# A change to a kernel

A Trainium2 kernel in Tile. Each change is traced through the code before it is run; then its result is given, and at the end why.

## The inputs

From the reference program:

~~~python
D_MODEL = 1024
BATCH = 1
SEQ = 1024
DEPTH = 1
CHUNK = 64
Q_BLOCK = 128
SB_WIDTH = D_MODEL // 2
SB_HEAD_DIM = 64
SB_HEADS = SB_WIDTH // SB_HEAD_DIM
ML_WIDTH = D_MODEL - SB_WIDTH
ML_HEADS = 4
ML_HEAD_DIM = ML_WIDTH // ML_HEADS
MIX_WIDTH = SB_WIDTH + ML_WIDTH
CONV_WIDTH = 4
IN_SIZES = (SB_WIDTH, SB_WIDTH, SB_WIDTH, 2 * ML_WIDTH, ML_WIDTH, ML_WIDTH, ML_HEADS, ML_HEADS)
IN_WIDTH = 3 * SB_WIDTH + 4 * ML_WIDTH + 2 * ML_HEADS
PEER_HEADS = 8
PEER_NKEYS = 128
PEER_EXPERTS = PEER_NKEYS * PEER_NKEYS
PEER_TOPK = 16
PEER_QDIM = 256
PEER_HALF = PEER_QDIM // 2
PEER_TOKEN_BLOCK = 128
N_MOD = 6
EPS = 1e-6
kernel_name = "hybrid_stickbreak_mlstm_peer_adaln"
_drawn_inputs = setup_inputs
def setup_inputs(seed: int = 0) -> dict:
    key = jax.random.key(seed)
    ks = jax.random.split(key, 20)
    nrm = jax.random.normal
    D = D_MODEL
    return {
        "x": nrm(ks[0], (BATCH, SEQ, D), jnp.float32),
        "c": nrm(ks[1], (BATCH, D), jnp.float32),
        "w_ada": nrm(ks[2], (DEPTH, D, N_MOD * D), jnp.float32) * (0.5 * D ** -0.5),
        "b_ada": nrm(ks[3], (DEPTH, N_MOD * D), jnp.float32) * 0.02,
        "g_norm1": 1.0 + 0.02 * nrm(ks[4], (DEPTH, D), jnp.float32),
        "w_in": nrm(ks[5], (DEPTH, D, IN_WIDTH), jnp.float32) * D ** -0.5,
        "b_igate": 0.1 * nrm(ks[6], (DEPTH, ML_HEADS), jnp.float32),
        "b_fgate": 3.0 + 3.0 * jax.random.uniform(ks[7], (DEPTH, ML_HEADS), jnp.float32),
        "conv_w": nrm(ks[8], (DEPTH, CONV_WIDTH, 2 * ML_WIDTH), jnp.float32) * CONV_WIDTH ** -0.5,
        "g_q_sb": 1.0 + 0.02 * nrm(ks[9], (DEPTH, SB_HEAD_DIM), jnp.float32),
        "g_k_sb": 1.0 + 0.02 * nrm(ks[10], (DEPTH, SB_HEAD_DIM), jnp.float32),
        "g_out_sb": 1.0 + 0.02 * nrm(ks[11], (DEPTH, SB_HEADS, SB_HEAD_DIM), jnp.float32),
        "g_out_ml": 1.0 + 0.02 * nrm(ks[12], (DEPTH, ML_HEADS, ML_HEAD_DIM), jnp.float32),
        "w_out": nrm(ks[13], (DEPTH, MIX_WIDTH, D), jnp.float32) * MIX_WIDTH ** -0.5,
        "g_norm2": 1.0 + 0.02 * nrm(ks[14], (DEPTH, D), jnp.float32),
        "w_q_peer": nrm(ks[15], (DEPTH, D, PEER_HEADS * PEER_QDIM), jnp.float32) * D ** -0.5,
        "sub_keys": nrm(ks[16], (DEPTH, PEER_HEADS, 2, PEER_NKEYS, PEER_HALF), jnp.float32) * PEER_HALF ** -0.5,
        "expert_u": nrm(ks[17], (DEPTH, PEER_EXPERTS, D), jnp.float32) * D ** -0.5,
        "expert_v": nrm(ks[18], (DEPTH, PEER_EXPERTS, D), jnp.float32),
    }
def setup_inputs(seed=0):
    import zlib
    import numpy as np
    out = dict(_drawn_inputs(seed))
    spreads = {}
    factors = {'g_norm1': 4.454,
     'b_igate': 200.0,
     'g_q_sb': 7.626,
     'g_k_sb': 7.393,
     'g_out_sb': 50.415,
     'g_out_ml': 81.545,
     'g_norm2': 15.128}
    for name, (base, spread) in spreads.items():
        noise = np.random.default_rng([zlib.crc32(name.encode()), seed]).standard_normal(out[name].shape)
        drawn = base * np.exp(spread * noise) if base else spread * noise
        out[name] = __import__('jax').numpy.asarray(drawn.astype(out[name].dtype))
    for name, factor in factors.items():
        out[name] = (out[name] * factor).astype(out[name].dtype)
    return out
~~~

## The kernel

This version passes the check below. Parts that the changes do not touch are left out, as marked.

~~~python
from contextlib import ExitStack
from itertools import islice
import concourse.bass as bass
import concourse.tile as tile
from concourse import mybir
from concourse.masks import make_identity
F32 = mybir.dt.float32
F32R = mybir.dt.float32r
BF16 = mybir.dt.bfloat16
I32 = mybir.dt.int32
U32 = mybir.dt.uint32
AF = mybir.ActivationFunctionType
ALU = mybir.AluOpType
AX = mybir.AxisListType
P = 128
S = 1024
D = 1024
# ... lines 18 to 34 stand in the diff
EPS = 1e-6
NEG = -1e30
NSEL = 128
CNT = [16, 8, 5, 4, 3, 2, 2, 2] + [1] * 8
START = [sum(CNT[:r]) for r in range(17)]
NCAND = START[16]
def woven(*parts):
    live = [[g, 0, n] for g, n in parts]
    while live:
        x = min(live, key=lambda x: x[1] / x[2])
        step = next(x[0], live)
        if step is live:
            live.remove(x)
        else:
            x[1] += step or 1
            yield step
def weave(*parts):
    run(woven(*parts))
def chain(*gs):
    for g in gs:
        yield from g
# ... lines 56 to 61 stand in the diff
class Kernel:
    def __init__(self, ctx, tc, a, outs, dbg=None):
        self.ctx, self.tc, self.nc, self.a, self.outs, self.dbg = ctx, tc, tc.nc, a, outs, dbg
    def split(self, src, hi, lo, hi_eng="s", lo_eng="v"):
        nc = self.nc
        if hi_eng == "s":
            nc.scalar.copy(hi, src)
        else:
            nc.vector.tensor_copy(hi, src)
        e = nc.vector if lo_eng == "v" else nc.gpsimd
        e.tensor_sub(lo, src, hi.bitcast(F32))
    def mm3(self, out, sh, sl, mh, ml, start, stop, skip=False):
        mm = self.nc.tensor.matmul
        mm(out, sh, mh, start=start, stop=False, skip_group_check=skip)
        mm(out, sh, ml, start=False, stop=False, skip_group_check=skip)
        mm(out, sl, mh, start=False, stop=stop, skip_group_check=skip)
    def dump(self, name, ap, sl=None):
        if self.dbg and name in self.dbg:
            dst = self.dbg[name]
            self.nc.sync.dma_start(dst if sl is None else dst[sl], ap)
# ... lines 82 to 105 left out
        self.mean64 = c.tile([P, P], F32, name="mean64")
# ... lines 107 to 131 left out
        self.mean1024 = c.tile([P, P], F32, name="mean1024")
        nc.gpsimd.memset(self.mean1024, 1.0 / D)
        self.mod = c.tile([P, 48], F32, name="mod")
        self.mod_q = c.tile([P, 2, 48], F32, name="mod_q")
        self.scol = c.tile([P, KB], F32, name="scol")
        self.scol2 = c.tile([P, KB], F32, name="scol2")
# ... lines 138 to 161 left out
        nc.scalar.activation(t, t, AF.Ln, bias=1.0)
# ... lines 163 to 168 left out
    def rsqrt_wide(self, ms, tag, n=H, pool=None):
        nc, w = self.nc, pool or self.wk
        y = w.tile([P, H], F32, tag="rw_y", name=f"rwy{tag}", bufs=2)[:, :n]
        nc.scalar.activation(y, ms, AF.Ln, bias=self.eps[:, 0:1])
        nc.scalar.activation(y, y, AF.Exp, scale=-0.5)
        t = w.tile([P, H], F32, tag="rw_t", name=f"rwt{tag}", bufs=1)[:, :n]
        nc.scalar.activation(t, y, AF.Square)
        nc.vector.scalar_tensor_tensor(out=t, in0=ms, scalar=self.eps[:, 0:1], in1=t, op0=ALU.add, op1=ALU.mult)
        nc.vector.tensor_scalar(out=t, in0=t, scalar1=-0.5, scalar2=1.5, op0=ALU.mult, op1=ALU.add)
        nc.vector.tensor_mul(y, y, t)
        return y
    def weights(self, src, name, pool=None):
        w = pool or self.wp
        wh = w.tile([P, KB, 128], F32R, tag="wh", name=f"wh{name}", bufs=2)
        wl = w.tile([P, KB, 128], F32R, tag="wl", name=f"wl{name}", bufs=2)
        for q in range(4):
            ks = slice(2 * q, 2 * q + 2)
            wf = w.tile([P, 2, 128], F32, tag="wf", name=f"wf{name}_{q}", bufs=3)
            self.nc.sync.dma_start(wf, src[:, ks])
            self.split(wf, wh[:, ks], wl[:, ks], "s", "g")
        return wh, wl
    def start(self, hp, st):
        nc, a, pp = self.nc, self.a, self.pp
        xs = st.tile([P, KB, S], F32, tag="xs", name="xs")
        self.hh = hp.tile([P, KB, S], F32R, tag="hh", name="hh")
        self.hl = hp.tile([P, KB, S], F32R, tag="hl", name="hl")
# ... lines 195 to 199 left out
                sq = st.tile([P, H], F32, tag="sq", name=f"sqx{f}_{k}", bufs=3)
# ... lines 201 to 222 left out
    def shifted(self, u, shift, hi, lo):
        nc = self.nc
        nc.scalar.activation(hi, u, AF.Identity, bias=shift)
        nc.vector.scalar_tensor_tensor(out=lo, in0=u, scalar=shift, in1=hi.bitcast(F32), op0=ALU.add,
                                       op1=ALU.subtract)
    def feat(self, nb, name, pool=None, tag="mm"):
        wh, wl = self.weights(self.a["w_in"][nb], name, pool)
        for f in range(2):
            fs = slice(f * H, f * H + H)
            ps = self.pp.tile([P, H], F32, tag=tag, name=f"ip{name}_{f}")
            for k in range(KB):
                self.mm3(ps, wh[:, k], wl[:, k], self.hh[:, k, fs], self.hl[:, k, fs], k == 0, k == KB - 1)
# ... lines 235 to 250 stand in the diff
        for isk in (1, 0):
            qk = self.parts("qk"[isk], f"s{p}")
            for f, ps in self.feat(isk * 4 + p, f"{'qk'[isk]}{p}", tag="mm" if p else "Cy"[isk]):
                nm = f"{'qk'[isk]}{p}_{f}"
                sq = w.tile([P, H], F32, tag="sq", name=f"sq{nm}", bufs=1)
                nc.scalar.activation(sq, ps, AF.Square)
                q = w.tile([P, H], F32, tag="kst", name=f"n{nm}", bufs=4)
                nc.scalar.copy(q, ps)
                ms = pp.tile([P, H], F32, tag="mm" if p else "z", name=f"ms{nm}")
# ... lines 260 to 269 left out
    def proj_v(self, nb, name, v, dst):
        nc, w = self.nc, self.wk
        for f, ps in self.feat(nb, name):
            t = w.tile([P, H], F32, tag="kst", name=f"{name}_{f}", bufs=4)
            nc.scalar.copy(t, ps)
            tp = self.pp.tile([P, H], F32, tag="mm", name=f"t{name}_{f}")
            for i in range(4):
                sl = slice(i * P, (i + 1) * P)
                nc.tensor.transpose(tp[:, sl], t[:, sl], self.ident)
# ... lines 279 to 287 stand in the diff
        kv = []
        for isk in (1, 0):
            b = 4 * isk + h
            tail = None
            hi, lo = self.parts("qk"[isk], f"m{h}")
# ... lines 293 to 302 left out
                ca = w.tile([P, H], F32, tag="kst", name=f"cacc{b}_{f}", bufs=4)
# ... lines 304 to 307 left out
                t = w.tile([P, H], F32, tag="kst", name=f"csig{b}_{f}", bufs=4)
# ... lines 309 to 316 left out
        for f, ps in self.feat(24 + h, f"o{h}"):
            o = w.tile([P, H], F32, tag="kst", name=f"o{h}_{f}", bufs=4)
            t = w.tile([P, H], F32, tag="kst", name=f"osig{h}_{f}", bufs=4)
# ... lines 320 to 324 left out
        for f, ps in self.feat(28, "g", pool):
            self.nc.scalar.activation(self.graw[:, f * H : f * H + H], ps[0:36], AF.Identity, bias=self.bif[0:36, 0:1])
    def gates(self):
        nc, w, pp, c = self.nc, self.wk, self.pp, self.cp
        sel = w.tile([4, 4, P], F32, tag="sq", name="sel", bufs=1)
# ... lines 330 to 368 left out
        self.bias = {}
        for T in range(1, NT):
            B = c.tile([P, T, 4], F32, name=f"B{T}")
            pt = tot[:, T - 1]
            if T > 1:
                nc.vector.tensor_tensor(out=B[:, 0 : T - 1], in0=self.bias[T - 1],
                                        in1=pt.unsqueeze(1).to_broadcast([P, T - 1, 4]), op=ALU.add)
            nc.vector.tensor_add(B[:, T - 1], self.ucol[:, T - 1], pt)
            self.bias[T] = B
# ... lines 378 to 384 stand in the diff
        n = width - off
        diag, first, last = j * P >= t0, j == nb - 1, j == 0
        z = [pp.tile([P, H], F32, tag="z", name=f"z{nm}_{e}")[:, :n] for e in range(2)]
        ts = slice(q0 + off, q0 + width)
# ... lines 389 to 402 left out
        nc.scalar.activation(L, L, AF.Ln, bias=1.0)
# ... lines 404 to 407 left out
        mm(Cl, self.tri_r, Lh, start=first, stop=False, skip_group_check=True)
        mm(Cl, self.tri_r, Ll, start=False, stop=True, skip_group_check=True)
        W = new("W", 2)
        nc.vector.tensor_sub(W, zs, Cl)
        if not last:
            mm(Cl, self.cot_r, Lh, start=False, stop=False, skip_group_check=True)
            mm(Cl, self.cot_r, Ll, start=False, stop=True, skip_group_check=True)
# ... lines 415 to 478 stand in the diff
        nc.sync.dma_start(raw, src)
        hi, lo = [w.tile([P, n], F32R, tag=f"q{x}{tag}", name=f"q{x}r{nm}", bufs=2) for x in "hl"]
        self.split(raw, hi, lo, "s", "g")
        return hi, lo
    def stream(self, src, nm, tag):
        nc, w = self.nc, self.ak
        got = {}
        def get(j):
            if j not in got:
                raw = w.tile([P, 2, P], F32, tag="kvr", name=f"kvr{nm}_{j}", bufs=3)
                nc.sync.dma_start(raw, src[:, j])
                got[j] = [w.tile([P, 2, P], F32R, tag=f"k{x}{tag}", name=f"kv{x}{nm}_{j}", bufs=2) for x in "hl"]
                self.split(raw, *got[j], "s", "g")
            hi, lo = got[j]
            return [(hi[:, x], lo[:, x]) for x in range(2)]
# ... lines 494 to 514 stand in the diff
        for j in range(nb):
            off = max(0, j * P - t0)
            live = slice(off, n)
            (kjh, kjl), (vjh, vjl) = kv(j)
# ... lines 519 to 547 left out
        nc.vector.tensor_mul(y, N, d)
        sq = w.tile([P, H], F32, tag="sq", name=f"sqm{nmh}", bufs=1)[:, :n]
        nc.scalar.activation(sq, y, AF.Square)
        ms = pp.tile([P, H], F32, tag="z", name=f"ms{nmh}")[:, :n]
# ... lines 552 to 681 stand in the diff
        ixf = new("ixf", 2, 16)
        v.tensor_copy(ixf, tix)
        i1, i2 = ixf[:, :, 0], ixf[:, :, 1]
        cand = new("cand", NCAND)
# ... lines 686 to 695 left out
        bp = new("bp", 16, dt=U32)
# ... lines 697 to 703 left out
        pos = new("pos", 16, dt=BF16)
# ... lines 705 to 715 left out
        st = new("st", 16, dt=I32)
        v.tensor_single_scalar(st, xi, 63, op=ALU.bitwise_and)
        stf = X
        v.tensor_copy(stf, st)
        e1 = new("e1", 16)
        v.tensor_sub(e1, xs, stf)
# ... lines 722 to 734 stand in the diff
        v.tensor_reduce(out=sm, in_=g, axis=AX.X, op=ALU.add)
        v.reciprocal(sm, sm)
        v.tensor_tensor(out=g, in0=g, in1=sm.to_broadcast([P, nt, 16]), op=ALU.mult)
    def lookup(self, pos, row, op, val, out, nm, w):
# ... lines 739 to 741 left out
        v.tensor_tensor(out=hit, in0=pos.unsqueeze(2).to_broadcast(bc),
                        in1=self.rows[:, row].unsqueeze(1).to_broadcast(bc), op=op)
        big = w.tile(bc, F32, tag="big", name=f"big{nm}_{row}", bufs=1)
        nc.gpsimd.tensor_tensor(out=big, in0=hit, in1=val.unsqueeze(3).to_broadcast(bc), op=ALU.mult)
# ... lines 746 to 786 stand in the diff
        nc.vector.tensor_copy(i1, tp[:, 0:P])
        i2g = wb.tile([P, 2, P], F32, tag="wi2", name=f"wi2_{T}")
# ... lines 789 to 795 stand in the diff
                nm = f"{T}_{hf}_{q}"
                o1 = wb.tile([P, P, 4], BF16, tag="wo1", name=f"wo1_{nm}", bufs=4)
                nc.vector.tensor_tensor(out=o1, in0=self.iota_b, in1=i1[:, ts].unsqueeze(1).to_broadcast([P, P, 4]),
                                        op=ALU.is_equal)
                o2 = wb.tile([P, 4, P], F32, tag="wo2", name=f"wo2_{nm}", bufs=4)
                if q % 8 in ACT_HOT:
                    for t in range(4):
                        nc.scalar.activation(o2[:, t], self.iota, AF.Abs, bias=i2n[:, ts.start + t : ts.start + t + 1])
                    nc.scalar.activation(o2, o2, AF.Relu, scale=-1.0, bias=1.0)
                else:
                    nc.vector.tensor_tensor(out=o2, in0=self.iota.unsqueeze(1).to_broadcast([P, 4, P]),
                                            in1=i2g[:, 0, ts].unsqueeze(2).to_broadcast([P, 4, P]), op=ALU.is_equal)
# ... lines 808 to 819 stand in the diff
        y = dn.tile([P, KB, ND], F32, tag="dy", name="dy", bufs=1)
        held = []
        for b in range(NB):
# ... lines 823 to 829 left out
            vh = dn.tile([P, D], F32R, tag="vh", name=f"vh{b}", bufs=GB + 1)
            vl = dn.tile([P, D], F32R, tag="vl", name=f"vl{b}", bufs=GB + 1)
# ... lines 832 to 842 left out
            g3 = g.rearrange("p (g t) -> p g t", t=TB)
            nc.vector.tensor_mul(g3, g3, wt[:, :, b % BB])
            gh = dn.tile([P, ND], F32R, tag="dgh", name=f"dgh{b}", bufs=GB + 1)
# ... lines 846 to 859 stand in the diff
    def dense_out(self, y, held, first):
        nc = self.nc
        for i in range(KB):
            ds = slice(i * P, (i + 1) * P)
# ... lines 864 to 871 stand in the diff
                    nc.vector.tensor_add(y[:, i, cs], y[:, i, cs], ps)
    def build(self):
        tc, nc, ctx, a = self.tc, self.nc, self.ctx, self.a
        self.consts()
# ... lines 876 to 886 stand in the diff
        self.pp = pool("ps", 2, space=bass.MemoryType.PSUM)
        self.kv = {}
        with ExitStack() as st:
            open_ = lambda n: st.enter_context(tc.tile_pool(name=n, bufs=1, reuse_waits="tile"))
# ... lines 891 to 898 left out
            with tc.tile_pool(name="st", bufs=1, reuse_waits="tile") as self.wk:
                self.start(hp, self.wk)
                self.gates_in(self.wk)
            self.wk = self.ak = open_("wk")
            run(self.proj_sb(0))
# ... lines 904 to 938 stand in the diff
    return np.concatenate([got[1].T, got[0]]).reshape(1, S, D)
def layouts(inputs):
    import numpy as np
    g = {k: np.asarray(v) for k, v in inputs.items()}
    x = g["x"][0]
    def col(v):
        return np.ascontiguousarray(v.reshape(-1, P).T)
# ... lines 946 to 984 left out
    outs = [nc.dram_tensor(f"out_{i}_dram", shape, F32, kind="ExternalOutput").ap() for i, (shape, _) in enumerate(OUTS)]
# ... lines 986 to 989 left out
~~~

## The check

Each version is built for the chip and then run in the instruction-level simulator with its race detector on. The run must end, and the outputs must be finite and agree with the reference within bounds. A version can fail by a data race, a semaphore race, a deadlock, NaN or inf, wrong values, a read of memory that it has not written, or a refusal by the build. The simulator fills memory that was never written with NaN and refuses most reads of bytes that still belong to an earlier tile. Tile gives a tile its slot at its first write; tiles of one tag take their slots in the order in which the code first writes them, while other ready work may be reordered; a deadlock over slots is found when the kernel is built.

## Change 1, to the kernel above

~~~diff
--- before.py
+++ after.py
@@ -18,17 +18,18 @@
 KB = D // P
 H = 512
 NT = S // P
-ND = 640
-TG = ND // P
-NG = NT - TG
-GRP = [(0, 320), (320, 320)]
-SETS = [(0, 5), (5, 3)]
-CUTS = [[(0, 384), (384, 256)], [(0, 384)]]
-UNITS = [(0, 3), (3, 2), (5, 2), (7, 1)]
-CW = 384
+ND = 576
+G = S - ND
+NH = G // P
+HALF = G % P
+ND0 = ND - H
+GRP = [(0, ND // 2), (ND // 2, ND // 2)]
+UNITS = [(0, 4), (4, 2), (6, 2)]
 TB = 32
 BB = 4
 Y_STEP = 2.5
+Y_BY = 500
+G_STEP = 4.0
 ACT_HOT = (1, 3, 5, 7)
 NB = 128
 GB = 2
@@ -56,6 +57,14 @@
 def weighed(g, weight):
     for _ in g:
         yield weight
+def urgent(tc, g, by):
+    end = object()
+    while True:
+        with tc.high_priority(by):
+            step = next(g, end)
+        if step is end:
+            return
+        yield step
 def run(g):
     for _ in g:
         pass
@@ -235,16 +244,15 @@
             yield f, ps
     def parts(self, tag, name):
         w = self.wk
-        return [w.tile([P, ND], F32R, tag=tag + x, name=f"{tag}{x}{name}", bufs=2) for x in "hl"]
+        return [w.tile([P, H], F32R, tag=tag + x, name=f"{tag}{x}{name}", bufs=2) for x in "hl"]
     def keep(self, src, f, parts, kv, q):
         nc = self.nc
-        n = min(H, ND - f * H)
-        es = slice(f * H, f * H + n)
         if kv is not None:
             nc.sync.dma_start(kv[:, 4 * f : 4 * f + 4, 0], src.rearrange("p (i n) -> p i n", n=P))
         elif f:
-            nc.sync.dma_start(q, src[:, n:])
-        self.split(src[:, :n], parts[0][:, es], parts[1][:, es], "s", "g")
+            nc.sync.dma_start(q, src)
+        if not f:
+            self.split(src, parts[0], parts[1], "s", "g")
     def proj_sb(self, p):
         nc, w, pp = self.nc, self.wk, self.pp
         kv = []
@@ -279,9 +287,8 @@
             t = w.tile([P, H], F32, tag="kst", name=f"d{name}_{f}", bufs=4)
             nc.scalar.copy(t, tp)
             nc.sync.dma_start(dst[:, 4 * f : 4 * f + 4, 1], t.rearrange("p (i n) -> p i n", n=P))
-            n = min(H, ND - f * H)
-            es = slice(f * H, f * H + n)
-            self.split(t[:, :n], v[0][:, es], v[1][:, es], "s", "g")
+            if not f:
+                self.split(t, v[0], v[1], "s", "g")
             yield
     def proj_ml(self, h):
         nc, w = self.nc, self.wk
@@ -378,7 +385,7 @@
     def stick_step(self, c, j, k, q, v):
         nc, w, pp = self.nc, self.ak, self.pp
         mm = nc.tensor.matmul
-        t0, width, q0, C, Y, name, own = c
+        t0, width, q0, C, Y, name = c
         nb = (t0 + width) // P
         nm = f"{name}_{j}"
         off = max(0, j * P - t0)
@@ -415,64 +422,41 @@
         nc.scalar.activation(W, W, AF.Exp)
         Wh, Wl = new("Wh", 2, F32R), new("Wl", 2, F32R)
         self.split(W, Wh, Wl, "v", "g")
-        self.mm3(Y[:, :, off:], v[0], v[1], Wh, Wl, first and own, last, True)
+        self.mm3(Y[:, :, off:], v[0], v[1], Wh, Wl, first, last, True)
     def stick(self, p, u):
         nc, w, pp = self.nc, self.ak, self.pp
-        s0, n0 = SETS[u][0] * P, SETS[u][1] * P
-        y = w.tile([P, n0], F32, tag="yo", name=f"ysb{p}_{u}", bufs=1)
-        def open_(t0, n):
-            if u and n == P:
-                CY = pp.tile([P, 2, 2, P], F32, tag="C", name=f"CY{p}_{t0}")
-                return t0, n, t0 - s0, CY[:, 0], CY[:, 1], f"{p}_{t0}", False
-            C, Y = [pp.tile([P, 2, 256], F32, tag=t, name=f"{t}{p}_{t0}")[:, :, :n] for t in "Cy"]
-            return t0, n, t0 - s0, C, Y, f"{p}_{t0}", True
-        def close(c):
-            t0, n, _, _, Y, _, _ = c
+        s0 = u * H
+        y = w.tile([P, H], F32, tag="yo", name=f"ysb{p}_{u}", bufs=1)
+        if u:
+            q = self.load_q(self.qs_d[p], f"s{p}", "", H)
+            kv = self.stream(self.kvs_d[p], f"s{p}", "")
+        else:
+            kh, kl, qh, ql, vh, vl = self.kv["s", p]
+            q = qh, ql
+            kv = lambda j: [(kh[:, j * P : (j + 1) * P], kl[:, j * P : (j + 1) * P]), (vh[:, j], vl[:, j])]
+        runs = []
+        for t0 in (s0 + 256, s0):
+            C, Y = [pp.tile([P, 2, 256], F32, tag=t, name=f"{t}{p}_{t0}") for t in "Cy"]
+            runs.append((t0, 256, t0 - s0, C, Y, f"{p}_{t0}"))
+        for j in range(4 * u + 3, -1, -1):
+            k, v = kv(j)
+            for c in runs:
+                if j * P < c[0] + c[1]:
+                    self.stick_step(c, j, k, q, v)
+                    yield
+        for t0, n, c0, _, Y, _ in runs:
             for e in range(2):
                 es = slice(64 * e, 64 * e + 64)
-                nc.scalar.copy(y[es, t0 - s0 : t0 - s0 + n], Y[es, e])
-        if u:
-            q = self.load_q(self.qs_d[p], f"s{p}", "", S - ND)
-            kv = self.stream(self.kvs_d[p], f"s{p}", "")
-            cs = [open_(896, 128), open_(640, 256)]
-            for j in range(7, -1, -1):
-                k, v = kv(j)
-                for c in cs:
-                    if j * P < c[0] + c[1]:
-                        self.stick_step(c, j, k, q, v)
-                        yield
-            for c in cs:
-                close(c)
-        else:
-            kh, kl, qh, ql, vh, vl = self.kv["s", p]
-            def run_(cs):
-                for t0, n in cs:
-                    c = open_(t0, n)
-                    for j in range((t0 + n) // P - 1, -1, -1):
-                        js = slice(j * P, (j + 1) * P)
-                        self.stick_step(c, j, (kh[:, js], kl[:, js]), (qh, ql), (vh[:, j], vl[:, j]))
-                        yield
-                    close(c)
-            live = [run_([(512, 128)]), run_([(256, 256), (0, 256)])]
-            while live:
-                for g in list(live):
-                    if next(g, live) is live:
-                        live.remove(g)
-                    else:
-                        yield
-        for c0, n in CUTS[u]:
-            cs = slice(c0, c0 + n)
-            yf = y[:, cs]
-            sq = w.tile([P, H], F32, tag="sq", name=f"sqy{p}_{u}_{c0}", bufs=1)[:, :n]
-            nc.scalar.activation(sq, yf, AF.Square)
-            ms = pp.tile([P, H], F32, tag="z", name=f"msy{p}_{u}_{c0}")[:, :n]
-            nc.tensor.matmul(ms, self.mean64, sq, start=True, stop=True)
-            r = self.rsqrt_wide(ms, f"y{p}_{u}_{c0}", n, w)
-            nc.vector.scalar_tensor_tensor(out=yf, in0=yf, scalar=self.gsb[:, p : p + 1], in1=r, op0=ALU.mult,
-                                           op1=ALU.mult)
-            self.dump("ysb", yf, (slice(p * P, (p + 1) * P), slice(s0 + c0, s0 + c0 + n)))
-            nc.sync.dma_start(self.mix_d[u][p][:, cs], yf)
-            yield
+                nc.scalar.copy(y[es, c0 : c0 + n], Y[es, e])
+        sq = w.tile([P, H], F32, tag="sq", name=f"sqy{p}_{u}", bufs=1)
+        nc.scalar.activation(sq, y, AF.Square)
+        ms = pp.tile([P, H], F32, tag="z", name=f"msy{p}_{u}")
+        nc.tensor.matmul(ms, self.mean64, sq, start=True, stop=True)
+        r = self.rsqrt_wide(ms, f"y{p}_{u}", H, w)
+        nc.vector.scalar_tensor_tensor(out=y, in0=y, scalar=self.gsb[:, p : p + 1], in1=r, op0=ALU.mult, op1=ALU.mult)
+        self.dump("ysb", y, (slice(p * P, (p + 1) * P), slice(s0, s0 + H)))
+        nc.sync.dma_start(self.mix_d[u][p], y)
+        yield
     def load_q(self, src, nm, tag, n):
         nc, w = self.nc, self.ak
         raw = w.tile([P, n], F32, tag="qraw", name=f"qraw{nm}", bufs=2)
@@ -494,21 +478,21 @@
         return get
     def mlstm(self, h, u):
         nc, w, pp = self.nc, self.ak, self.pp
-        f = u >= 2
+        f = u > 0
         t0, n = UNITS[u][0] * P, UNITS[u][1] * P
         q0 = 0 if f else t0
         fs = slice(t0, t0 + n)
         nb = (t0 + n) // P
         nmh = f"m{h}_{u}"
         if f:
-            qh, ql = self.load_q(self.qm_d[h][:, t0 - ND : t0 - ND + n], nmh, "m", n)
+            qh, ql = self.load_q(self.qm_d[h][:, t0 - H : t0 - H + n], nmh, "m", n)
             kv = self.stream(self.kvm_d[h], nmh, "m")
-            both = pp.tile([P, 2, 256], F32, tag="y", name=f"nd{nmh}")
+            both = pp.tile([P, 2, 256], F32, tag="mm", name=f"nd{nmh}")
             N, dn = both[:, 0, :n], both[:, 1, :n]
         else:
             kh, kl, qh, ql, vh, vl = self.kv["m", h]
             kv = lambda j: [(x[:, j * P : (j + 1) * P] for x in (kh, kl)), (x[:, j] for x in (vh, vl))]
-            N, dn = [pp.tile([P, H], F32, tag="yC"[u], name=f"{x}{nmh}")[:, :n] for x in ("num", "den")]
+            N, dn = [pp.tile([P, H], F32, tag="y", name=f"{x}{nmh}")[:, :n] for x in ("num", "den")]
         new = lambda t, nm, b=2, dt=F32: w.tile([P, 256 if f else H], dt, tag="m" * f + t, name=nm, bufs=2 if f else b)
         dmb = new("dmb", f"dmb{nmh}")[:, :n]
         nc.sync.dma_start(dmb, self.dm_d[h, fs].partition_broadcast(P))
@@ -552,130 +536,126 @@
         nc.tensor.matmul(ms, self.mean128, sq, start=True, stop=True)
         r = self.rsqrt_wide(ms, nmh, n, w)
         nc.vector.scalar_tensor_tensor(out=y, in0=y, scalar=self.gml[:, h : h + 1], in1=r, op0=ALU.mult, op1=ALU.mult)
-        nc.sync.dma_start(self.mix_d[f][4 + h][:, t0 - f * ND : t0 - f * ND + n], y)
+        nc.sync.dma_start(self.mix_d[f][4 + h][:, t0 - f * H : t0 - f * H + n], y)
         yield
     def out_proj(self, f, w):
         nc, a, pp = self.nc, self.a, self.pp
-        t0, n = SETS[f][0] * P, SETS[f][1] * P
-        cuts = [(slice(c, c + m), slice(t0 + c, t0 + c + m), m) for c, m in CUTS[f]]
+        gl = slice(f * H, f * H + H)
         if f:
-            big = lambda nm: [w.tile([P, KB, n], F32, tag="big1", name=nm, bufs=1)]
+            mx = [self.dh.tile([P, KB, H], F32R, tag=f"big{x}", name=f"mx{x}", bufs=1) for x in "hl"]
         else:
-            big = lambda nm: [self.dh.tile([P, KB, n], F32R, tag=f"big{x}", name=f"{nm}{x}", bufs=1) for x in "hl"]
-        mx = big(f"mx{f}")
-        cost = n / ND
+            mx = [w.tile([P, KB, H], F32, tag="big", name="mx", bufs=1)]
         for k in range(KB):
-            for lo, gl, m in cuts:
-                v = mx[0][:, k, lo] if f else w.tile([P, CW], F32, tag="kst", name=f"mx{k}_{m}", bufs=4)[:, :m]
-                nc.sync.dma_start(v, self.mix_d[f][k][:, lo])
-                if k >= 4:
-                    o = w.tile([P, CW], F32, tag="rq", name=f"mo{f}_{k}_{m}", bufs=2)[:, :m]
-                    nc.sync.dma_start(o, self.o_d[k - 4][:, gl])
-                    nc.vector.tensor_mul(v, v, o)
-                if not f:
-                    self.split(v, mx[0][:, k, lo], mx[1][:, k, lo], "s", "v")
-        yield 8 * cost
-        acc = w.tile([P, ND], F32, tag="acc", name=f"acc{f}", bufs=1)
+            v = w.tile([P, H], F32, tag="kst", name=f"mx{f}_{k}", bufs=4) if f else mx[0][:, k]
+            nc.sync.dma_start(v, self.mix_d[f][k])
+            if k >= 4:
+                o = w.tile([P, H], F32, tag="rq", name=f"mo{f}_{k}", bufs=2)
+                nc.sync.dma_start(o, self.o_d[k - 4][:, gl])
+                nc.vector.tensor_mul(v, v, o)
+            if f:
+                self.split(v, mx[0][:, k], mx[1][:, k], "s", "v")
+        yield 7
+        acc = w.tile([P, H], F32, tag="acc", name=f"acc{f}", bufs=1)
         for i in range(KB):
-            wt = self.whole(w, a["w_out"][i], f"wo{i}") if f else self.weights(a["w_out"][i], f"wo{i}", w)
-            for c, (lo, gl, m) in enumerate(cuts):
-                ps = pp.tile([P, H], F32, tag="mm", name=f"op{f}_{i}_{c}")[:, :m]
-                self.product(ps, wt, mx, lo)
-                x1 = w.tile([P, CW], F32, tag="kst", name=f"xr{f}_{i}_{c}", bufs=4)[:, :m]
-                nc.sync.dma_start(x1, a["xT"][:, i, gl])
-                nc.vector.scalar_tensor_tensor(out=x1, in0=ps, scalar=self.mod[:, 16 + i : 17 + i], in1=x1,
-                                               op0=ALU.mult, op1=ALU.add)
-                nc.sync.dma_start(self.x1_d[i][:, gl], x1)
-                self.dump("x1T", x1, (slice(i * P, (i + 1) * P), gl))
-                if i:
-                    sq = w.tile([P, CW], F32, tag="sq", name=f"sqh{f}_{i}_{c}", bufs=2)[:, :m]
-                    nc.scalar.activation(sq, x1, AF.Square)
-                    nc.gpsimd.tensor_add(acc[:, lo], acc[:, lo], sq)
-                else:
-                    nc.scalar.activation(acc[:, lo], x1, AF.Square)
-                if f:
-                    self.to_tokens(i, x1, self.x1t_d, w)
-            yield 6 * cost
-        r = []
-        for c, (lo, gl, m) in enumerate(cuts):
-            ms = pp.tile([P, H], F32, tag="mm", name=f"msh{f}_{c}")[:, :m]
-            nc.tensor.matmul(ms, self.mean1024, acc[:, lo], start=True, stop=True)
-            r.append(self.rsqrt_wide(ms, f"h{f}_{c}", m, w))
-        h2 = big(f"h2{f}")
-        if not f:
+            wt = self.weights(a["w_out"][i], f"wo{i}", w) if f else self.whole(w, a["w_out"][i], f"wo{i}")
+            ps = pp.tile([P, H], F32, tag="mm", name=f"op{f}_{i}")
+            self.product(ps, wt, mx)
+            x1 = w.tile([P, H], F32, tag="kst", name=f"xr{f}_{i}", bufs=4)
+            nc.sync.dma_start(x1, a["xT"][:, i, gl])
+            nc.vector.scalar_tensor_tensor(out=x1, in0=ps, scalar=self.mod[:, 16 + i : 17 + i], in1=x1, op0=ALU.mult,
+                                           op1=ALU.add)
+            nc.sync.dma_start(self.x1_d[i][:, gl], x1)
+            self.dump("x1T", x1, (slice(i * P, (i + 1) * P), gl))
+            if i:
+                sq = w.tile([P, H], F32, tag="sq", name=f"sqh{f}_{i}", bufs=1)
+                nc.scalar.activation(sq, x1, AF.Square)
+                nc.gpsimd.tensor_add(acc, acc, sq)
+            else:
+                nc.scalar.activation(acc, x1, AF.Square)
+            if not f:
+                self.to_tokens(i, x1, self.x1t_d, w)
+            yield 6
+        ms = pp.tile([P, H], F32, tag="mm", name=f"msh{f}")
+        nc.tensor.matmul(ms, self.mean1024, acc, start=True, stop=True)
+        r = self.rsqrt_wide(ms, f"h{f}", H, w)
+        if f:
+            h2 = [self.dh.tile([P, KB, ND], F32R, tag=f"big{x}", name=f"dh{x}", bufs=1) for x in "hl"]
             self.dhh, self.dhl = h2
+            h2 = [x[:, :, ND0:] for x in h2]
+        else:
+            h2 = [w.tile([P, KB, H], F32, tag="big", name="h2", bufs=1)]
         for k in range(KB):
-            for c, (lo, gl, m) in enumerate(cuts):
-                u = w.tile([P, CW], F32, tag="kst", name=f"h2{f}_{k}_{c}", bufs=4)[:, :m]
-                nc.sync.dma_start(u, self.x1_d[k][:, gl])
-                nc.vector.scalar_tensor_tensor(out=u, in0=u, scalar=self.scol2[:, k : k + 1], in1=r[c], op0=ALU.mult,
-                                               op1=ALU.mult)
-                sh = self.mod[:, 24 + k : 25 + k]
-                if f:
-                    nc.scalar.activation(h2[0][:, k, lo], u, AF.Identity, bias=sh)
-                    self.to_tokens(k, h2[0][:, k, lo], self.h2_d, w)
-                else:
-                    self.shifted(u, sh, h2[0][:, k, lo], h2[1][:, k, lo])
-            yield 5 * cost
+            u = w.tile([P, H], F32, tag="kst", name=f"h2{f}_{k}", bufs=4)
+            nc.sync.dma_start(u, self.x1_d[k][:, gl])
+            nc.vector.scalar_tensor_tensor(out=u, in0=u, scalar=self.scol2[:, k : k + 1], in1=r, op0=ALU.mult,
+                                           op1=ALU.mult)
+            sh = self.mod[:, 24 + k : 25 + k]
+            if f:
+                self.shifted(u, sh, h2[0][:, k], h2[1][:, k])
+                if ND0:
+                    e = w.tile([P, ND0], F32, tag="h2e", name=f"h2e{k}", bufs=2)
+                    nc.sync.dma_start(e, self.h2e_d[k])
+                    self.split(e, self.dhh[:, k, 0:ND0], self.dhl[:, k, 0:ND0], "s", "g")
+            else:
+                nc.scalar.activation(h2[0][:, k], u, AF.Identity, bias=sh)
+                self.to_tokens(k, h2[0][:, k], self.h2_d, w)
+                if ND0:
+                    nc.sync.dma_start(self.h2e_d[k], h2[0][:, k, G:])
+            yield 5
         self.h2[f] = h2
-    def product(self, ps, wt, x, cols):
+    def product(self, ps, wt, x):
         for k in range(KB):
             if len(x) == 2:
-                self.mm3(ps, wt[0][:, k], wt[1][:, k], x[0][:, k, cols], x[1][:, k, cols], k == 0, k == KB - 1)
+                self.mm3(ps, wt[0][:, k], wt[1][:, k], x[0][:, k], x[1][:, k], k == 0, k == KB - 1)
             else:
-                self.nc.tensor.matmul(ps, wt[:, k], x[0][:, k, cols], start=k == 0, stop=k == KB - 1)
+                self.nc.tensor.matmul(ps, wt[:, k], x[0][:, k], start=k == 0, stop=k == KB - 1)
     def whole(self, w, src, name):
         w = w.tile([P, KB, 128], F32, tag="wfull", name=f"wt{name}", bufs=3)
         self.nc.sync.dma_start(w, src)
         return w
     def to_tokens(self, i, src, dst, w):
         nc = self.nc
-        nm = f"{dst[0].name}_{i}"
-        tp = self.pp.tile([P, H], F32, tag="y", name=f"tp{nm}")
-        tk = w.tile([P, CW], F32, tag="rq", name=f"tk{nm}", bufs=2)
-        for q in range(NG):
+        nm = f"{dst.name}_{i}"
+        tp = self.pp.tile([P, H], F32, tag="mm", name=f"tp{nm}")
+        for q in range(4):
             nc.tensor.transpose(tp[:, q * P : (q + 1) * P], src[:, q * P : (q + 1) * P], self.ident)
-        nc.scalar.copy(tk, tp[:, 0 : NG * P])
-        for q in range(NG):
-            nc.sync.dma_start(dst[q][:, i * P : (i + 1) * P], tk[:, q * P : (q + 1) * P])
+        tk = w.tile([P, H], F32, tag="rq", name=f"tk{nm}", bufs=2)
+        nc.scalar.copy(tk, tp)
+        nc.sync.dma_start(dst[:, :, i * P : (i + 1) * P], tk.rearrange("p (q n) -> p q n", n=P))
     def route(self, f, w):
         nc, a, pp = self.nc, self.a, self.pp
-        nt = SETS[f][1]
-        cost = nt / TG
         for hp in range(16):
             if hp % 2 == 0:
-                top = w.tile([P, nt, 2, 16], F32, tag="top", name=f"top{f}_{hp}", bufs=2)
-                tix = w.tile([P, nt, 2, 16], U32, tag="tix", name=f"tix{f}_{hp}", bufs=2)
-            wt = self.whole(w, a["w_q"][hp], f"wq{hp}") if f else self.weights(a["w_q"][hp], f"wq{hp}", w)
-            sk = w.tile([P, P], F32, tag="sk", name=f"sk{f}_{hp}", bufs=2)
+                top = w.tile([P, 4, 2, 16], F32, tag="top", name=f"top{f}_{hp}", bufs=2)
+                tix = w.tile([P, 4, 2, 16], U32, tag="tix", name=f"tix{f}_{hp}", bufs=2)
+            nm = f"{f}_{hp}"
+            wt = self.weights(a["w_q"][hp], f"wq{hp}", w) if f else self.whole(w, a["w_q"][hp], f"wq{hp}")
+            sk = w.tile([P, P], F32, tag="sk", name=f"sk{nm}", bufs=2)
             nc.sync.dma_start(sk, a["skT"][:, hp])
-            for c, (c0, m) in enumerate(CUTS[f]):
-                nm = f"{f}_{hp}_{c}"
-                lo = slice(c0, c0 + m)
-                ps = pp.tile([P, H], F32, tag="mm", name=f"pq{nm}")[:, :m]
-                self.product(ps, wt, self.h2[f], lo)
-                q = w.tile([P, CW], F32, tag="rq", name=f"rq{nm}", bufs=2)[:, :m]
-                nc.scalar.copy(q, ps)
-                sc = pp.tile([P, H], F32, tag="mm", name=f"sc{nm}")
-                for i in range(m // P):
-                    ts = slice(i * P, (i + 1) * P)
-                    nc.tensor.matmul(sc[:, ts], q[:, ts], sk, start=True, stop=True)
-                for i in range(m // P):
-                    s = sc[:, i * P : (i + 1) * P]
-                    t, ix = top[:, c0 // P + i, hp % 2], tix[:, c0 // P + i, hp % 2]
-                    nc.vector.max(out=t[:, 0:8], in_=s)
-                    nc.vector.max_index(ix[:, 0:8], t[:, 0:8], s)
-                    mr = w.tile([P, P], F32, tag="mr", name=f"mr{nm}_{i}", bufs=2)
-                    nc.vector.match_replace(out=mr, in_to_replace=t[:, 0:8], in_values=s, imm_value=NEG)
-                    nc.vector.max(out=t[:, 8:16], in_=mr)
-                    nc.vector.max_index(ix[:, 8:16], t[:, 8:16], mr)
-            yield 11 * cost
+            ps = pp.tile([P, H], F32, tag="mm", name=f"pq{nm}")
+            self.product(ps, wt, self.h2[f])
+            q = w.tile([P, H], F32, tag="rq", name=f"rq{nm}", bufs=2)
+            nc.scalar.copy(q, ps)
+            sc = pp.tile([P, H], F32, tag="mm", name=f"sc{nm}")
+            for i in range(4):
+                ts = slice(i * P, (i + 1) * P)
+                nc.tensor.matmul(sc[:, ts], q[:, ts], sk, start=True, stop=True)
+            for i in range(4):
+                s = sc[:, i * P : (i + 1) * P]
+                t, ix = top[:, i, hp % 2], tix[:, i, hp % 2]
+                nc.vector.max(out=t[:, 0:8], in_=s)
+                nc.vector.max_index(ix[:, 0:8], t[:, 0:8], s)
+                mr = w.tile([P, P], F32, tag="mr", name=f"mr{nm}_{i}", bufs=2)
+                nc.vector.match_replace(out=mr, in_to_replace=t[:, 0:8], in_values=s, imm_value=NEG)
+                nc.vector.max(out=t[:, 8:16], in_=mr)
+                nc.vector.max_index(ix[:, 8:16], t[:, 8:16], mr)
+            yield 9
             if hp % 2:
                 self.level2(f, hp // 2, top, tix, w)
-                yield 14 * cost
+                yield 11
     def level2(self, f, h, top, tix, w):
         nc, v = self.nc, self.nc.vector
-        nt = SETS[f][1]
+        nt = 4
         nm = f"{f}_{h}"
         new = lambda t, *shape, dt=F32: w.tile([P, nt, *shape], dt, tag=t, name=f"{t}{nm}", bufs=1)
         s1, s2 = top[:, :, 0], top[:, :, 1]
@@ -722,13 +702,13 @@
         v.tensor_sub(pos, pos, stf)
         e2 = dX
         self.lookup(pos, 1, ALU.is_equal, i2, e2, nm, w)
-        if f:
+        if not f:
             v.scalar_tensor_tensor(out=xs, in0=e1, scalar=2.0, in1=e2, op0=ALU.mult, op1=ALU.add)
             v.tensor_copy(self.idx[:, :, h], xs)
-        else:
-            v.tensor_copy(self.i2[:, :, h], e2)
-            v.tensor_scalar(out=self.i1[:, :, h], in0=e1, scalar1=1.0 / 64, scalar2=None, op0=ALU.mult)
-        g = self.gate[:, SETS[f][0] : SETS[f][0] + nt, h]
+        src, dst = (slice(0, 4), slice(1, 5)) if f else (slice(3, 4), slice(0, 1))
+        v.tensor_copy(self.i2[:, dst, h], e2[:, src])
+        v.tensor_scalar(out=self.i1[:, dst, h], in0=e1[:, src], scalar1=1.0 / 64, scalar2=None, op0=ALU.mult)
+        g = self.gate[:, 4 * f : 4 * f + 4, h]
         v.tensor_tensor(out=g, in0=bs, in1=bs[:, :, 0:1].to_broadcast([P, nt, 16]), op=ALU.subtract)
         nc.scalar.activation(g, g, AF.Exp)
         sm = new("sm", 1)
@@ -746,41 +726,61 @@
         v.tensor_reduce(out=out, in_=big.rearrange("p t q k -> p t k q"), axis=AX.X, op=ALU.add)
     def gather(self, T):
         nc, a, g = self.nc, self.a, self.gp
+        half = T == NH
+        n = HALF if half else P
+        ns = NSEL * n // P
         h2 = g.tile([P, D], F32, tag="gh2", name=f"gh2_{T}", bufs=1)
-        nc.sync.dma_start(h2, self.h2_d[T - TG])
-        idx = self.idx[:, T - TG].rearrange("p h k -> p (h k)")
-        A = g.tile([P, NSEL], F32, tag="gA", name=f"gA{T}", bufs=2)
-        for k in range(NSEL):
+        nc.sync.dma_start(h2[0:n], self.h2_d[0:n, T])
+        idx = self.idx[:, T].rearrange("p h k -> p (h k)")
+        gate = self.gate[:, T].rearrange("p h k -> p (h k)")
+        if half:
+            nc.sync.dma_start(h2[n:P], self.h2_d[0:n, T])
+            ix = g.tile([P, NSEL], I32, tag="gix", name="gix", bufs=1)
+            gt = g.tile([P, NSEL], F32, tag="ggt", name="ggt", bufs=1)
+            for dst, src in ((ix, idx), (gt, gate)):
+                nc.vector.tensor_copy(dst[0:n, 0:ns], src[0:n, 0:ns])
+                nc.sync.dma_start(dst[n:P, 0:ns], src[0:n, ns:NSEL])
+            idx, gate = ix[:, 0:ns], gt[:, 0:ns]
+        A = g.tile([P, NSEL], F32, tag="gA", name=f"gA{T}", bufs=2)[:, 0:ns]
+        for k in range(ns):
             u = g.tile([P, D], F32, tag="gu", name=f"gu{T}_{k}", bufs=4)
             nc.gpsimd.indirect_dma_start(out=u, out_offset=None, in_=a["U"],
                                          in_offset=bass.IndirectOffsetOnAxis(ap=idx[:, k : k + 1], axis=0))
             nc.vector.scalar_tensor_tensor(out=u, in0=u, scalar=1.0, in1=h2, op0=ALU.mult, op1=ALU.mult,
                                            accum_out=A[:, k : k + 1])
-            yield
-        nc.scalar.activation(A, A, AF.Gelu)
-        nc.vector.tensor_mul(A, A, self.gate[:, T].rearrange("p h k -> p (h k)"))
+            yield G_STEP
+        self.gelu(A, A)
+        nc.vector.tensor_mul(A, A, gate)
         y = g.tile([P, D], F32, tag="gy", name=f"gy{T}", bufs=1)
         nc.vector.memset(y, 0.0)
-        for k in range(NSEL):
+        for k in range(ns):
             vv = g.tile([P, D], F32, tag="gu", name=f"gv{T}_{k}", bufs=4)
             nc.gpsimd.indirect_dma_start(out=vv, out_offset=None, in_=a["V"],
                                          in_offset=bass.IndirectOffsetOnAxis(ap=idx[:, k : k + 1], axis=0))
             nc.vector.scalar_tensor_tensor(out=y, in0=vv, scalar=A[:, k : k + 1], in1=y, op0=ALU.mult, op1=ALU.add)
-            yield
+            yield G_STEP
         x1 = g.tile([P, D], F32, tag="gu", name=f"gx1_{T}", bufs=4)
-        nc.sync.dma_start(x1, self.x1t_d[T - TG])
+        if half:
+            nc.sync.dma_start(x1[0:n], y[n:P])
+            nc.vector.tensor_add(y[0:n], y[0:n], x1[0:n])
+            x1 = g.tile([P, D], F32, tag="gu", name=f"gx2_{T}", bufs=4)
+        nc.sync.dma_start(x1[0:n], self.x1t_d[0:n, T])
         g2 = g.tile([P, D], F32, tag="gu", name=f"g2_{T}", bufs=4)
-        nc.sync.dma_start(g2, self.g2_d.partition_broadcast(P))
-        nc.vector.tensor_mul(y, y, g2)
-        nc.vector.tensor_add(y, y, x1)
-        nc.sync.dma_start(self.outs[0][(T - TG) * P : (T - TG + 1) * P, :], y)
+        nc.sync.dma_start(g2[0:n], self.g2_d.partition_broadcast(n))
+        nc.vector.tensor_mul(y[0:n], y[0:n], g2[0:n])
+        nc.vector.tensor_add(y[0:n], y[0:n], x1[0:n])
+        nc.sync.dma_start(self.outs[0][T * P : T * P + n, :], y[0:n])
+    def gelu(self, out, x):
+        self.nc.scalar.activation(out, x, AF.Gelu)
     def gathers(self):
-        for T in range(TG, NT):
+        for T in range((G + P - 1) // P):
             yield from self.gather(T)
     def wbuild(self, T, wb):
         nc, pp = self.nc, self.pp
-        srcs = [x[:, T].rearrange("p h k -> p (h k)") for x in (self.i1, self.i2, self.gate)]
-        tp = pp.tile([P, H], F32, tag="z", name=f"wtp{T}")
+        tag = "z" if T else "mm"
+        gate = self.gate[:, 3 + T]
+        srcs = [x.rearrange("p h k -> p (h k)") for x in (self.i1[:, T], self.i2[:, T], gate)]
+        tp = pp.tile([P, H], F32, tag=tag, name=f"wtp{T}")
         for i, src in enumerate(srcs):
             nc.tensor.transpose(tp[:, i * P : (i + 1) * P], src, self.ident)
         i1 = wb.tile([P, P], BF16, tag="wi1", name=f"wi1_{T}")
@@ -789,7 +789,7 @@
         nc.vector.tensor_copy(i2g, tp[:, P : 3 * P].rearrange("p (a b) -> p a b", b=P))
         i2n = wb.tile([P, P], F32, tag="wi3", name=f"wi3_{T}")
         nc.vector.tensor_scalar(out=i2n, in0=i2g[:, 0], scalar1=-1.0, scalar2=None, op0=ALU.mult)
-        for hf in range(P // TB):
+        for hf in range(0 if T else (P - ND0) // TB, P // TB):
             st = wb.tile([P, P, TB], F32, tag="wst", name=f"wst{T}_{hf}", bufs=2)
             for q in range(TB // 4):
                 ts = slice(TB * hf + 4 * q, TB * hf + 4 * q + 4)
@@ -808,12 +808,12 @@
                 m = wb.tile([P, P, 4], F32, tag="wm", name=f"wm_{nm}", bufs=4)
                 nc.gpsimd.tensor_tensor(out=m, in0=o1, in1=i2g[:, 1, ts].unsqueeze(1).to_broadcast([P, P, 4]),
                                         op=ALU.mult)
-                ps = pp.tile([P, 4, P], F32, tag="z", name=f"wps{nm}")
+                ps = pp.tile([P, 4, P], F32, tag=tag, name=f"wps{nm}")
                 for t in range(4):
                     nc.tensor.matmul(ps[:, t], o2[:, t], m[:, :, t], start=True, stop=True)
                 nc.scalar.copy(st[:, :, 4 * q : 4 * q + 4], ps.rearrange("p t n -> p n t"))
                 yield 1.8
-            nc.sync.dma_start(self.w_d[P // TB * T + hf], st)
+            nc.sync.dma_start(self.w_d[P // TB * T + hf - (P - ND0) // TB], st)
     def dense(self, dn):
         nc, a, pp = self.nc, self.a, self.pp
         hh, hl = self.dhh, self.dhl
@@ -846,14 +846,14 @@
             gl = dn.tile([P, ND], F32R, tag="dgl", name=f"dgl{b}", bufs=GB + 1)
             self.split(g, gh, gl)
             held.append((vh, vl, gh, gl))
-            yield
-            if len(held) > GB or b == NB - 1:
-                self.dense_out(y, held, b <= GB)
+            yield 6
+            while len(held) > GB or (held and b == NB - 1):
+                self.dense_out(y, held[:GB], b <= GB)
                 held = held[GB:]
-                yield
+                yield 12
         for i in range(KB):
             x1 = dn.tile([P, ND], F32, tag="dg", name=f"dx1_{i}", bufs=3)
-            nc.sync.dma_start(x1, self.x1_d[i][:, 0:ND])
+            nc.sync.dma_start(x1, self.x1_d[i][:, G:])
             nc.vector.scalar_tensor_tensor(out=x1, in0=y[:, i], scalar=self.mod[:, 40 + i : 41 + i], in1=x1,
                                            op0=ALU.mult, op1=ALU.add)
             nc.sync.dma_start(self.outs[1][i * P : (i + 1) * P, :], x1)
@@ -864,8 +864,8 @@
             for ci, (c0, n) in enumerate(GRP):
                 cs = slice(c0, c0 + n)
                 ps = self.pp.tile([P, H], F32, tag="mm" if ci else "y", name=f"dy{i}_{ci}")[:, :n]
-                for q, (vh, vl, gh, gl) in enumerate(held[:GB]):
-                    self.mm3(ps, vh[:, ds], vl[:, ds], gh[:, cs], gl[:, cs], q == 0, q == GB - 1)
+                for q, (vh, vl, gh, gl) in enumerate(held):
+                    self.mm3(ps, vh[:, ds], vl[:, ds], gh[:, cs], gl[:, cs], q == 0, q == len(held) - 1)
                 if first:
                     nc.vector.tensor_copy(y[:, i, cs], ps)
                 else:
@@ -876,11 +876,12 @@
         pool = lambda n, b, **kw: ctx.enter_context(tc.tile_pool(name=n, bufs=b, **kw))
         dr = pool("dr", 1, space=bass.MemoryType.DRAM)
         tiles = lambda nm, n, shape: [dr.tile(shape, F32, name=f"{nm}{i}") for i in range(n)]
-        self.o_d, self.mix_d = tiles("o_d", 4, [P, S]), [tiles(f"mix_d{f}_", KB, [P, n * P]) for f, (_, n) in enumerate(SETS)]
+        self.o_d, self.mix_d = tiles("o_d", 4, [P, S]), [tiles(f"mix_d{f}_", KB, [P, H]) for f in range(2)]
         self.kvs_d, self.kvm_d = tiles("kvs_d", 4, [P, NT, 2, P]), tiles("kvm_d", 4, [P, NT, 2, P])
-        self.qs_d, self.qm_d = tiles("qs_d", 4, [P, S - ND]), tiles("qm_d", 4, [P, S - ND])
+        self.qs_d, self.qm_d = tiles("qs_d", 4, [P, H]), tiles("qm_d", 4, [P, H])
         self.x1_d = tiles("x1_d", KB, [P, S])
-        self.x1t_d, self.h2_d = tiles("x1t_d", NG, [P, D]), tiles("h2_d", NG, [P, D])
+        self.x1t_d, self.h2_d = dr.tile([P, 4, D], F32, name="x1t_d"), dr.tile([P, 4, D], F32, name="h2_d")
+        self.h2e_d = tiles("h2e_d", KB, [P, ND0])
         self.dm_d, self.enm_d = dr.tile([4, S], F32, name="dm_d"), dr.tile([4, S], F32, name="enm_d")
         self.g2_d = dr.tile([D], F32, name="g2_d")
         self.w_d = dr.tile([ND // TB, P, NB, TB], F32, name="w_d")
@@ -904,35 +905,40 @@
             self.gates()
             rest = self.mod_rest(self.wk)
             for h in range(4):
-                weave((self.proj_ml(h), 6), (self.stick(h, 0), 13))
-                units = [(self.mlstm(h, 1), 6), (self.mlstm(h, 0), 4)]
+                weave((self.proj_ml(h), 6), (self.stick(h, 0), 7))
                 if h < 3:
-                    weave((self.proj_sb(h + 1), 6), *units, (islice(rest, 11), 11))
+                    weave((self.proj_sb(h + 1), 6), (self.mlstm(h, 0), 5), (islice(rest, 11), 11))
                 else:
-                    weave((chain(*map(self.proj_o, range(4))), 8), *units, (rest, 1))
-        self.dh, sel = pool("dh", 1, reuse_waits="tile"), pool("selp", 1, reuse_waits="tile")
-        self.i1 = sel.tile([P, TG, 8, 16], F32, tag="i1", name="i1")
-        self.i2 = sel.tile([P, TG, 8, 16], F32, tag="i2", name="i2")
-        self.idx = sel.tile([P, NG, 8, 16], I32, tag="idx", name="idx")
+                    weave((chain(*map(self.proj_o, range(4))), 8), (self.mlstm(h, 0), 5), (rest, 1))
+        run_in = lambda name, side="left": tc.tile_pool(name=name, bufs=1, side=side, reuse_waits="tile")
+        sel = ctx.enter_context(run_in("selp"))
+        self.i1 = sel.tile([P, 5, 8, 16], F32, tag="i1", name="i1")
+        self.i2 = sel.tile([P, 5, 8, 16], F32, tag="i2", name="i2")
+        self.idx = sel.tile([P, 4, 8, 16], I32, tag="idx", name="idx")
         self.gate = sel.tile([P, NT, 8, 16], F32, tag="gate", name="gate")
-        run_in = lambda name, side: tc.tile_pool(name=name, bufs=1, side=side, reuse_waits="tile")
-        def left():
-            with run_in("wk0", "left") as w:
+        self.h2 = {}
+        def first():
+            with run_in("wk0") as w:
                 yield from chain(self.out_proj(0, w), self.route(0, w))
-            with run_in("wb", "left") as w:
-                yield from chain(*(self.wbuild(T, w) for T in range(TG)))
-        def right():
+            if ND0:
+                with run_in("wb0") as w:
+                    yield from self.wbuild(0, w)
+        def second():
             with run_in("ak3", "right") as self.ak:
-                y = lambda p: (self.stick(p, 1), 16)
-                m = lambda h: (chain(self.mlstm(h, 2), self.mlstm(h, 3)), 17)
-                yield from weighed(chain(woven(y(0)), *(woven(y(p), m(p - 1)) for p in (1, 2, 3)), woven(m(3))), Y_STEP)
+                y = lambda p: (self.stick(p, 1), 15)
+                m = lambda h: (chain(self.mlstm(h, 1), self.mlstm(h, 2)), 16)
+                yield from urgent(tc, weighed(chain(woven(y(0)), *(woven(y(p), m(p - 1)) for p in (1, 2, 3)), woven(m(3))), Y_STEP), Y_BY)
+        weave((first(), 1), (second(), 1))
+        self.dh = ctx.enter_context(run_in("dh"))
+        self.gp = ctx.enter_context(run_in("gp"))
+        def third():
             with run_in("wk1", "right") as w:
                 yield from chain(self.out_proj(1, w), self.route(1, w))
-        self.h2 = {}
-        weave((left(), 1), (right(), 1))
-        self.gp = pool("gp", 1, reuse_waits="tile")
-        with tc.tile_pool(name="dn", bufs=1, reuse_waits="tile") as dn:
-            weave((self.dense(dn), 2 * NB), (self.gathers(), NG * 256))
+            with run_in("wb", "right") as w:
+                yield from chain(*(self.wbuild(T, w) for T in range(1, 5)))
+            with run_in("dn", "right") as dn:
+                yield from self.dense(dn)
+        weave((third(), 1), (self.gathers(), 1))
 OUTS = [((S - ND, D), "float32"), ((D, ND), "float32")]
 def assemble(got):
     import numpy as np
~~~

### Trace

1. Hunks in order.
- Constants: ND=576, G=448, NH=3, HALF=64, ND0=64, GRP=(0,288),(288,288), UNITS=(0,4),(4,2),(6,2).
- `urgent`: wraps a generator in `tc.high_priority`.
- `parts`, `keep`, `proj_v`: parts shrink to [P,512] and are split only for f=0; the q spill becomes 512 wide.
- `stick_step`, `stick`: two 256-wide runs per unit, each holding one "C" and one "y" bank.
- `mlstm`: u=0 takes two "y" banks; u=1,2 take one "mm" bank; offsets use H.
- `out_proj`, `product`, `to_tokens`, `route`: the roles swap, so f=0 is the gathered half. `mx` and `h2` of f=0 take tag "big" in `w` (formerly "big1"). `h2e_d` is new, and `tp` moves to "mm".
- `level2`: nt=4; `idx` is written for f=0; `i1`, `i2` get five tiles.
- `gather`, `gathers`: T=0..3, the last a half tile with `gix`, `ggt`.
- `wbuild`: gate offset 3, `hf` range, `w_d` index, PSUM tag.
- `dense`, `dense_out`: `while` over `held`; x1 from columns `G:`.
- `build`: DRAM shapes, pool order, new weaves.

2. `stick`. u=0: runs start at 256 and 0, j=3..0; key columns reach 511, inside the [P,512] part. u=1: runs at 768 and 512, j=7..0; q0 is 256 and 0 in the 512-wide `qs_d`. Steps number 4+2+1=7 and 8+6+1=15, as in the weaves. Each run owns its C and Y bank, so `start=first` clears no other group's bits. The copies fill `y` columns 256..511 and 0..255 on both partition halves before `sq` reads it.

3. `mlstm`. u=1: t0=512, n=256, `qm_d` columns 0..255, nb=6. u=2: t0=768, columns 256..511, nb=8. Together they fill `mix_d[1][4+h]`; u=0 fills `mix_d[0][4+h]`. PSUM stays at four tags of two banks. u=0 holds both "y" banks while woven with `proj_sb(h + 1)`, whose tag is "mm" for p>0, so no clash there. How N and dn are started in their shared bank is in lines left out.

4. `out_proj(0)`. `mx` holds the one "big" slot of `wk0` until the product of i=7. `h2` is first written after `rsqrt_wide`, which depends on `acc` of i=7, so this handover completes. `h2e_d[k]` receives columns 448..511, 64 wide as declared. `to_tokens` writes four token tiles into [P,4,D]. Then `self.h2[f] = h2` passes the "big" tile on to `route`.

5. Who else uses "big" in `wk0`? `first()` runs `chain(self.out_proj(0, w), self.route(0, w))` with one `w`. `route` calls `self.level2(f, hp // 2, top, tix, w)`, which calls `self.lookup(pos, 1, ALU.is_equal, i2, e2, nm, w)`. There stands `big = w.tile(bc, F32, tag="big", name=f"big{nm}_{row}", bufs=1)`. Pool, tag and `bufs=1` are those of `h2`. The old name "big1" kept the two apart. `h2` is read by `self.product(ps, wt, self.h2[f])` on every hp up to 15, while the first lookup comes after hp=1. The GpSimd write of `big` therefore needs the slot that `h2` frees only after the product of hp=15.

6. Can the scheduler run the products of hp=2..15 ahead of that lookup? Trips by hand, with "tix" at `bufs=2`, "ixf" at `bufs=1` and "mm" at two banks:
- hp=0,1 write tix0. Head 0 runs `v.tensor_copy(ixf, tix)`, which releases tix0. `i2` is a view of ixf0 and is the `val` of `nc.gpsimd.tensor_tensor(out=big, in0=hit, in1=val...)`. That instruction has no slot, so ixf0 stays held.
- hp=2,3 write tix2 in the second slot. Head 1's copy into its `ixf` needs the single slot of ixf0, so it does not run and tix2 stays held.
- hp=4,5 write tix4 in the slot of tix0. Its reader is head 2's copy, behind head 1's, so tix4 stays held.
- hp=6: `nc.vector.max_index(ix[:, 0:8], t[:, 0:8], s)` is the first write of tix6 and finds both slots taken. It also reads `s`, a slice of sc6, so sc6 keeps its "mm" bank.
- hp=7: pq7 can use the other bank and frees it after `nc.scalar.copy(q, ps)`. sc7 takes it and stays, since its `max_index` also writes tix6.
- hp=8: pq8 has no bank. The products of hp=8..15 never run, and `h2` is never released.
The `both` tiles of `mlstm` share "mm" and can only take banks away, so the stall may come sooner but not later. The cycle is big → h2 → pq8 → sc6/sc7 → tix6 → tix2 → ixf → big. Every link is a slot bound or a data dependency, so no reordering opens it.

7. f=1 is free of this: `mx` and `h2` use "bigh" and "bigl" in `self.dh`, and `wk1` has "big" for the lookup only. The 576-wide `dhh`, `dhl` get columns 64..575 from `shifted` and 0..63 from `h2e_d`, tokens 448..1023 in order.

8. `level2` and `wbuild`. f=0 copies token tile 3 into `i1[:, 0]`, `i2[:, 0]`; f=1 fills 1..4, matching `gate[:, 3 + T]`. T=0 runs hf=2,3 into `w_d[0]`, `w_d[1]`; T=1 gives 2..5; T=4 gives 14..17. `w_d` has 576/32=18 entries, all written.

9. `gather` at T=3: n=64, ns=64. `h2` partitions 64..127 repeat tokens 0..63 of the tile. `ix` and `gt` get selections 0..63 below and 64..127 above, and only columns 0..63 are read. The partition shifts are SBUF-to-SBUF DMAs; the two inputs of each `tensor_add` both start at partition 0. The tail holds at most three of the four "gu" slots. Rows 384..447 fit `outs[0]` of 448 rows.

10. `dense`. b=2: `held` has three, two go out with `first` true. b=4: again three, `first` false. b=126 leaves one; b=127 makes two, which go out in one pass and empty the list. All 128 blocks are summed once, with at most GB+1=3 live. The 288-column groups fit a bank.

11. `assemble`. The hunk ends at `import numpy as np`, and the next line is unchanged: `np.concatenate([got[1].T, got[0]])`. `outs[1]` now holds tokens 448..1023 and `outs[0]` tokens 0..447, so if the compared result passes through this line the rows come out rotated by 448. That would show as wrong values, but only after a finished run.

12. Space. `dh` falls from 2×20480 to 2×18432 bytes per partition, and `gp` gains 1 KiB. The totals of `wk1` and `dn` beside them cannot be formed, since several shapes are left out.

13. Weighing. Two faults stand on printed lines. The slot cycle of steps 5 and 6 holds on every schedule, and a deadlock over slots is found when the kernel is built, before any value is compared. The row order of step 11 ranks behind it. The forecast is a deadlock reported at build, with the lookup's `big` of head 0 waiting for the slot that `h2` of `out_proj(0)` keeps.

Verdict before the run: it deadlocks (chance of passing: 2 in 100).

### Result

The version deadlocked.

~~~text
DeadlockException: Deadlock detected!
Tile big0_0_0_6858 (needed by I-6859, InstTensorTensor from kernel.py::725) is waiting for a slot of tag 'big' of pool 'wk0' (bufs=1); all of that tag's slots are held by h2_5900.
Tile dmbm3_1_9657 (needed by I-9658, InstDMACopy from kernel.py::498) is waiting for a slot of tag 'mdmb' of pool 'ak3' (bufs=2); all of that tag's slots are held by dmbm2_1_8311, dmbm2_2_8882.
Tile ixf0_1_7335 (needed by I-7336, InstTensorCopy from kernel.py::663) is waiting for a slot of tag 'ixf' of pool 'wk0' (bufs=1); all of that tag's slots are held by ixf0_0_6812.
Tile pos0_1_7371 (needed by I-7372, InstTensorCopy from kernel.py::685) is waiting for a slot of tag 'pos' of pool 'wk0' (bufs=1); all of that tag's slots are held by pos0_0_6848.
Tile qhrm3_1_9652 (needed by I-9654, InstTensorCopy from kernel.py::77) is waiting for a slot of tag 'qhm' of pool 'ak3' (bufs=2); all of that tag's slots are held by qhrm2_1_8306, qhrm2_2_8877.
Tile kvhm2_1_2_8477 (needed by I-8479, InstTensorCopy from kernel.py::77) is waiting for a slot of tag 'khm' of pool 'ak3' (bufs=2); all of that tag's slots are held by kvhm2_1_0_8315, kvhm2_1_1_8339.
Tile enmm3_1_9848 (needed by I-9849, InstDMACopy from kernel.py::525) is waiting for a slot of tag 'mWh' of pool 'ak3' (bufs=2); all of that tag's slots are held by enmm2_1_8812, enmm2_2_9581.
Tile Dm2_1_4_8653 (needed by I-8654, InstTensorTensor from kernel.py::511) is waiting for a slot of tag 'mzs' of pool 'ak3' (bufs=2); all of that tag's slots are held by Dm2_1_2_8485, Dm2_1_3_8549.
Tile kvrs3_4_8668 (needed by I-8669, InstDMACopy from kernel.py::473) is waiting for a slot of tag 'kvr' of pool 'ak3' (bufs=3); all of that tag's slots are held by kvrm2_1_2_8475, kvrm2_1_3_8539, kvrm2_1_4_8643.
Tile bp0_2_7884 (needed by I-7886, InstMaxIndex from kernel.py::679) is waiting for a slot of tag 'bp' of pool 'wk0' (bufs=1); all of that tag's slots are held by bp0_1_7346.
[cut]
~~~

## Trying a fix

Steps 5 and 6 found it: `big0_0_0_6858` waits for the one "big" slot of `wk0`, held by `h2_5900`; the cut message's other waits likely follow. Out_proj needs its own tag, as "big1" was. Step 11's row order is mended too.

~~~diff
--- before.py
+++ after.py
@@ -545,5 +545,5 @@
             mx = [self.dh.tile([P, KB, H], F32R, tag=f"big{x}", name=f"mx{x}", bufs=1) for x in "hl"]
         else:
-            mx = [w.tile([P, KB, H], F32, tag="big", name="mx", bufs=1)]
+            mx = [w.tile([P, KB, H], F32, tag="big1", name="mx", bufs=1)]
         for k in range(KB):
             v = w.tile([P, H], F32, tag="kst", name=f"mx{f}_{k}", bufs=4) if f else mx[0][:, k]
@@ -584,5 +584,5 @@
             h2 = [x[:, :, ND0:] for x in h2]
         else:
-            h2 = [w.tile([P, KB, H], F32, tag="big", name="h2", bufs=1)]
+            h2 = [w.tile([P, KB, H], F32, tag="big1", name="h2", bufs=1)]
         for k in range(KB):
             u = w.tile([P, H], F32, tag="kst", name=f"h2{f}_{k}", bufs=4)
@@ -943,5 +943,5 @@
 def assemble(got):
     import numpy as np
-    return np.concatenate([got[1].T, got[0]]).reshape(1, S, D)
+    return np.concatenate([got[0], got[1].T]).reshape(1, S, D)
 def layouts(inputs):
     import numpy as np
~~~

`mx` hands "big1" to `h2` after the last product of `out_proj(0)`, and the lookups hold "big" alone, so `route` can proceed. `wk0` keeps 16 KiB per partition for "big1" and adds a lookup slot, likely 4 KiB; `dh`, formerly 40 KiB, is not open then, so space should suffice. With rows 0 to 447 from `got[0]`, the order is right. A fault in left-out lines, hidden by the deadlock, is the remaining risk. Chance of passing: 83 in 100.

The patched version passed the check.

The patched version passed in the simulator; it was not run on a chip. The separate tag cures the slot cycle; it adds no order and gives up only SBUF space in `wk0`. Renaming the tag in `lookup` instead would also do. The swap in `np.concatenate` was not tested alone, so the pass does not prove that it was needed.

## Why change 1 failed

The rule is Tile's: tiles of one tag in one pool share its `bufs` slots, and a slot returns only after the holder's last use. Before the change, `out_proj` kept its wide tiles under "big1" in `w` for f=1 and under "bigh" and "bigl" in `self.dh` for f=0, so the lookups had "big" to themselves.

On a chip. The build stops while the instructions are being ordered, so no program exists and nothing reaches a chip.

The trace in hindsight. Step 5 decided it, with the pair that the message names first. The wait of `ixf0_1_7335` on `ixf0_0_6812` confirms the "ixf" link of step 6; its "tix" and "mm" links do not show in the printed part and rest on the code. Steps 5 and 6 follow the printed `lookup` call with row 1, while by `name=f"big{nm}_{row}"` the tile named belongs to a call with row 0, in left-out lines; both need the same slot. The row order of step 11 is a second fault by the code; no run shows it failing alone. The pass of the patched version settles, for the simulator, the space doubt of step 12 and the start of N and dn in step 3.

To carry over. When a change adds a tile, renames its tag or moves it to another pool, search that pool for the same tag in every helper that receives it. Then check that some holder of that tag's slots can reach its last use without waiting, through data, through other slots or through any order that is kept (such as that of first writes within a tag), for the first write of the tile that needs the slot. With `bufs=1` there is only one such holder.
